# A change to a kernel

A Trainium2 kernel in raw Bass. Each change is traced through the code before it is run; then its result is given, and at the end why.

## The inputs

From the reference program:

~~~python
D_MODEL = 1024
BATCH = 1
SEQ = 1024
DEPTH = 1
D_MIX = D_MODEL
HEAD_DIM = 64
W_CONV = D_MIX // 4
W_SGU = D_MIX // 4
W_LRU = D_MIX // 2
H_CONV = W_CONV // HEAD_DIM
H_SGU = W_SGU // HEAD_DIM
H_LRU = W_LRU // HEAD_DIM
D_IN = 3 * W_CONV + 2 * W_SGU + 2 * W_LRU
CONV_A_WIDTH = 3
CONV_C_WIDTH = 4
CHUNK = 128
RGLRU_C = 8.0
N_EXPERTS = 32
TOP_K = 4
D_FF_EXPERT = D_MODEL
SWIGLU_LIMIT = 7.0
SWIGLU_ALPHA = 1.702
MOE_BLOCK = 128
N_MOD = 6
EPS = 1e-6
kernel_name = 'hybrid_conv_sgu_rglru_moe_adaln'
_drawn_inputs = setup_inputs
def setup_inputs(seed: int = 0) -> dict:
    key = jax.random.key(seed)
    ks = jax.random.split(key, 32)
    def nrm(k, shape, scale):
        return scale * jax.random.normal(k, shape, jnp.float32)
    u = jax.random.uniform(ks[16], (DEPTH, W_LRU), jnp.float32, minval=0.9, maxval=0.999)
    a0 = u ** (1.0 / RGLRU_C)
    rglru_lambda = jnp.log(a0) - jnp.log1p(-a0)
    return {
        'x': nrm(ks[0], (BATCH, SEQ, D_MODEL), 1.0),
        'c': nrm(ks[1], (BATCH, D_MODEL), 1.0),
        'norm1_g': 1.0 + nrm(ks[2], (DEPTH, D_MODEL), 0.02),
        'norm2_g': 1.0 + nrm(ks[3], (DEPTH, D_MODEL), 0.02),
        'w_ada': nrm(ks[4], (DEPTH, D_MODEL, N_MOD * D_MODEL), 0.2 * D_MODEL ** -0.5),
        'b_ada': nrm(ks[5], (DEPTH, N_MOD * D_MODEL), 0.02),
        'w_in': nrm(ks[6], (DEPTH, D_MODEL, D_IN), D_MODEL ** -0.5),
        'conv_a_w': nrm(ks[7], (DEPTH, CONV_A_WIDTH, W_CONV), CONV_A_WIDTH ** -0.5),
        'sgu_w': nrm(ks[8], (DEPTH, H_SGU, CHUNK, CHUNK), CHUNK ** -0.5),
        'sgu_b': 1.0 + nrm(ks[9], (DEPTH, H_SGU, CHUNK), 0.1),
        'sgu_ln_g': 1.0 + nrm(ks[10], (DEPTH, W_SGU), 0.02),
        'sgu_ln_b': nrm(ks[11], (DEPTH, W_SGU), 0.02),
        'conv_c_w': nrm(ks[12], (DEPTH, CONV_C_WIDTH, W_LRU), CONV_C_WIDTH ** -0.5),
        'conv_c_b': nrm(ks[13], (DEPTH, W_LRU), 0.02),
        'rglru_gate_w': nrm(ks[14], (DEPTH, 2, H_LRU, HEAD_DIM, HEAD_DIM), HEAD_DIM ** -0.5),
        'rglru_gate_b': nrm(ks[15], (DEPTH, 2, H_LRU, HEAD_DIM), 0.02),
        'rglru_lambda': rglru_lambda,
        'mix_norm_g': 1.0 + nrm(ks[17], (DEPTH, D_MIX), 0.02),
        'w_out': nrm(ks[18], (DEPTH, D_MIX, D_MODEL), D_MIX ** -0.5),
        'router_w': nrm(ks[19], (DEPTH, D_MODEL, N_EXPERTS), D_MODEL ** -0.5),
        'router_b': nrm(ks[20], (DEPTH, N_EXPERTS), 0.01),
        'expert_w1': nrm(ks[21], (DEPTH, N_EXPERTS, D_MODEL, 2 * D_FF_EXPERT), D_MODEL ** -0.5),
        'expert_b1': nrm(ks[22], (DEPTH, N_EXPERTS, 2 * D_FF_EXPERT), 0.01),
        'expert_w2': nrm(ks[23], (DEPTH, N_EXPERTS, D_FF_EXPERT, D_MODEL), D_FF_EXPERT ** -0.5),
        'expert_b2': nrm(ks[24], (DEPTH, N_EXPERTS, D_MODEL), 0.01),
        'final_norm_g': 1.0 + nrm(ks[25], (D_MODEL,), 0.02),
    }
def setup_inputs(seed=0):
    import zlib
    import numpy as np
    out = dict(_drawn_inputs(seed))
    spreads = {}
    factors = {'norm1_g': 7.444,
     'norm2_g': 5.266,
     'sgu_b': 5.975,
     'sgu_ln_g': 30.708,
     'sgu_ln_b': 33.997,
     'conv_c_b': 3.699,
     'rglru_gate_b': 8.0,
     'mix_norm_g': 8.0,
     'router_b': 7.367,
     'expert_b1': 25.751,
     'expert_b2': 64.0,
     'final_norm_g': 7.87}
    for name, (base, spread) in spreads.items():
        noise = np.random.default_rng([zlib.crc32(name.encode()), seed]).standard_normal(out[name].shape)
        drawn = base * np.exp(spread * noise) if base else spread * noise
        out[name] = __import__('jax').numpy.asarray(drawn.astype(out[name].dtype))
    for name, factor in factors.items():
        out[name] = (out[name] * factor).astype(out[name].dtype)
    return out
~~~

## The kernel

This version passes the check below. Parts that the changes do not touch are left out, as marked.

~~~python
import concourse.bass as bass
from concourse import mybir
from contextlib import ExitStack
P = 128
BANK = 512
def decoder_kernel(nc, x, c, norm1_g, norm2_g, w_ada, b_ada, w_in, conv_a_w, sgu_w, sgu_b, sgu_ln_g,
                   sgu_ln_b, conv_c_w, conv_c_b, gate_w, gate_b, lam, mix_g, w_out, router_w,
                   router_b, w1, b1, w2, b2, final_g, out):
    f32, f32r, bf16 = mybir.dt.float32, mybir.dt.float32r, mybir.dt.bfloat16
    i32, u32 = mybir.dt.int32, mybir.dt.uint32
    ALU, ACT, AX = mybir.AluOpType, mybir.ActivationFunctionType, mybir.AxisListType
    ds = bass.ds
    SEQ, D = x.shape[1], x.shape[2]
    TT, KT = SEQ // P, D // P
    E = router_w.shape[2]
    TOPK = 4
    FF = w2.shape[2]
# ... lines 18 to 25 left out
    NPASS = E + SEQ * TOPK // PASS
    NBLK = 2 * (NPASS + 1)
    KU = KT // 2
    UNIT = KU * BANK
    PADROW = SEQ
    mod_d = nc.dram_tensor("mod_d", (NMOD * D,), f32, kind="Internal").ap()
    x1_d = nc.dram_tensor("x1_d", (SEQ, D), f32, kind="Internal").ap()
# ... lines 33 to 38 stand in the diff
    outf = out[0]
    ctx = ExitStack()
    with ctx:
        def sb(name, shape, dt, where=ctx):
            return where.enter_context(nc.sbuf_tensor(name, shape, dt))
        def sem(name):
            return ctx.enter_context(nc.semaphore(name))
        rawA = sb("rawA", [P, 3, UNIT], f32)
        whi = sb("whi", [P, 3, KU, BANK], f32r)
        wlo = sb("wlo", [P, 3, KU, BANK], f32r)
        ident = sb("ident", [P, P], f32)
        idx_tab = sb("idx_tab", [P, NBLK], u32)
# ... lines 51 to 56 stand in the diff
        hTl = sb("hTl", [P, KT, SEQ], f32r, front)
        yT = sb("yT", [P, KT, SEQ], f32, front)
        T = sb("T", [P, 5, SEQ], f32, front)
# ... lines 60 to 94 left out
        dv = carve(TT * TOPK).rearrange("p (t k) -> p t k", k=TOPK)
        w4 = carve(TT * TOPK).rearrange("p (t k) -> p t k", k=TOPK)
# ... lines 97 to 112 left out
        sli = carve(TT * TOPK, i32)
        blki = carve(TT * TOPK, i32)
        remi = carve(TT * TOPK, i32)
        loci = carve(TT * TOPK, i32)
        pair = carve(TT * TOPK * 2, i32).rearrange("p (n c) -> p n c", c=2)
        tok = carve(TT, i32)
        pidi = carve(1, i32)
        pid = carve(1)
        pm = carve(4 * E).rearrange("p (a e) -> p a e", e=E)
        pcol = carve(4)
        pcoli = carve(2, i32)
        WdT = carve(P)
        assert tail0 <= KT * SEQ
        OH = T[:, 3, :].rearrange("p (n e) -> p n e", e=E)
        WOH = T[:, 4, :].rearrange("p (n e) -> p n e", e=E)
# ... lines 128 to 134 stand in the diff
        rawB = sb("rawB", [P, 3, UNIT], f32, held)
        whi3 = sb("whi3", [P, KU, BANK], f32r, held)
        wlo3 = sb("wlo3", [P, KU, BANK], f32r, held)
        b1s = sb("b1s", [P, 2, BANK], f32, held)
        back = ExitStack()
        xg = sb("xg", [P, 2, D], f32, back)
        xTh = sb("xTh", [P, 2, KT, P], f32r, back)
        xTl = sb("xTl", [P, 2, KT, P], f32r, back)
        HTh = sb("HTh", [P, 2, KT, P], f32r, back)
        HTl = sb("HTl", [P, 2, KT, P], f32r, back)
        g_sb = sb("g_sb", [P, 2, BANK], f32, back)
# ... lines 146 to 154 stand in the diff
        fa = sb("fa", [P, 3, D], f32, last)
        fsq = sb("fsq", [P, D], f32, last)
        fmod = sb("fmod", [P, 2, D], f32, last)
# ... lines 158 to 161 left out
        bk = [ctx.enter_context(nc.psum_tensor(f"bank{i}", [P, BANK], f32)) for i in range(8)]
# ... lines 163 to 165 left out
        s_used = sem("s_used")
# ... lines 167 to 205 left out
        s_o = sem("s_o")
# ... lines 207 to 215 left out
        s_g0 = sem("s_g0")
        s_g = sem("s_g")
        s_h2d = [sem("s_h2d0"), sem("s_h2d1")]
        s_pad = sem("s_pad")
# ... lines 220 to 223 left out
        s_r = sem("s_r")
        s_re = sem("s_re")
        s_rc = sem("s_rc")
        s_rk = sem("s_rk")
        s_wdt = sem("s_wdt")
        s_wdc = sem("s_wdc")
        s_b2 = sem("s_b2")
        s_b2m = sem("s_b2m")
        s_b2c = sem("s_b2c")
        s_b2d = [sem("s_b2d0"), sem("s_b2d1")]
        s_tab0 = sem("s_tab0")
        s_scat = sem("s_scat")
        s_tab = sem("s_tab")
        s_pt = sem("s_pt")
        s_ptl = sem("s_ptl")
        s_tabc = sem("s_tabc")
# ... lines 240 to 245 stand in the diff
        e_t = sem("e_t")
        e_g = sem("e_g")
# ... lines 248 to 250 left out
        e_H = sem("e_H")
# ... lines 252 to 254 left out
        e_xtp = sem("e_xtp")
        e_xth = sem("e_xth")
        e_xtl = sem("e_xtl")
# ... lines 258 to 263 stand in the diff
        e_go = sem("e_go")
        f_bc = sem("f_bc")
# ... lines 266 to 270 left out
        f_o = [sem(f"f_o{i}") for i in range(3)]
        e_end = sem("e_end")
# ... lines 273 to 278 stand in the diff
        MIX = ["S"] + [("L", j) for j in range(LJ // 2)] + [("C", j) for j in range(CJ)]
        order = [("ada", n, h) for n in range(4) for h in range(2)]
        rest = [("ada", n, h) for n in range(4, NMOD * D // BANK) for h in range(2)]
# ... lines 282 to 286 left out
        NF = len(order)
        ADA = [n for k, n, h in order if k == "ada" and h == 0]
# ... lines 289 to 313 left out
        HS = SEQ // 2
        def store_x1(eng, i):
            n, t = divmod(i, TT)
            eng.wait_ge(s_od, 4 * i + 4)
            eng.dma_start(x1_d[P * t:P * t + P, BANK * n:BANK * n + BANK], T[:, i % 2, BANK:2 * BANK])\
               .then_inc(s_x1[i % 2], 16)
        def store_h2(eng, t):
            eng.wait_ge(s_g, t + 1)
            eng.dma_start(h2_d[P * t:P * t + P, :], T[:, 2 + t % 2, :]).then_inc(s_h2d[t % 2], 16)
        def scatter(pool, blk):
            pool.indirect_dma_start(acc_d, bass.IndirectOffsetOnAxis(ap=idx_s[:, blk:blk + 1], axis=0),
# ... lines 325 to 330 stand in the diff
            return (wlo[:, v % 4] if v % 4 < 3 else wlo3[:, :, :]).rearrange("p k n -> p (k n)")
        ctx.enter_context(nc.allow_non_contiguous_dma(reason="small parameters, channels on partitions"))
        block = ctx.enter_context(nc.Block())
        @block.sync
        def _(eng):
            small = 0
            def load(dst, src):
                nonlocal small
                eng.dma_start(dst, src).then_inc(s_small, 16)
                small += 16
            def unit(u):
                kind, n, h = order[u]
                if u >= 3:
                    eng.wait_ge(s_used, u - 2)
                dst = rawA[:, u % 3, :].rearrange("p (k n) -> p k n", n=BANK)
                if kind == "mix":
                    at = 0
                    for s0, wd in columns(n):
                        src = w_in[0].rearrange("(k p) n -> p k n", p=P)[:, KU * h:KU * h + KU, s0:s0 + wd]
                        eng.dma_start(dst[:, :, at:at + wd], src).then_inc(s_raw[u % 3], 16)
# ... lines 351 to 383 left out
            for u in range(8, NF):
                unit(u)
                if u == 10:
# ... lines 387 to 392 left out
                    eng.dma_start(lng[:, 0, :], sgu_ln_g[0:1, :].to_broadcast([P, WC])).then_inc(s_lng, 16)
                    eng.dma_start(lng[:, 1, :], sgu_ln_b[0:1, :].to_broadcast([P, WC])).then_inc(s_lng, 16)
            eng.wait_ge(s_yl, KT)
            eng.wait_ge(s_ls, LJ + CJ)
            eng.wait_ge(s_adad[0], 16 * (NMOD * D // BANK // 2))
            eng.wait_ge(s_adad[1], 16 * (NMOD * D // BANK // 2))
# ... lines 399 to 411 left out
            for a, src in enumerate((mod_d[3 * D:4 * D].rearrange("(a n) -> a n", a=1),
                                     mod_d[4 * D:5 * D].rearrange("(a n) -> a n", a=1), norm2_g[0:1, :])):
                eng.dma_start(yT[:, a, :], src.to_broadcast([P, D])).then_inc(s_bc2, 16)
            eng.dma_start(rw, router_w[0].rearrange("(k p) e -> p k e", p=P)).then_inc(s_bc2, 16)
            eng.dma_start(rb, router_b[0:1, :].to_broadcast([P, E])).then_inc(s_bc2, 16)
            for i in range(2):
                eng.wait_ge(s_x1[i], 16 * TT)
            for t in range(TT):
                if t >= 2:
                    eng.wait_ge(s_g0, t - 1)
                    eng.wait_ge(s_sq2, t - 1)
                eng.dma_start(T[:, t % 2, :], x1_d[P * t:P * t + P, :]).then_inc(s_x2[t % 2], 16)
# ... lines 424 to 445 stand in the diff
                    ch, h = v // 2, v % 2
                    col = (ch % 2) * FF + (ch // 2) * BANK
                    w = w1[0, ds(e, 1)]
                else:
                    ch, h = (v - 8) % 2, (v - 8) // 2
                    col = ch * BANK
                    w = w2[0, ds(e, 1)]
                src = w.rearrange("a (k p) n -> p (a k) n", p=P)[:, KU * h:KU * h + KU, col:col + BANK]
                eng.dma_start(dst, src).then_inc(e_raw[v % 6], 16)
            def b1_chunk(e, ch):
# ... lines 456 to 482 stand in the diff
                            eng.wait_ge(e_t, 8 * p + 2 * (ch - 2) + 2)
                            b1_chunk(ex, ch)
                        if w in (11, 13):
                            ch = (w - 11) // 2
                            eng.wait_ge(e_t, 8 * p + 2 * (ch + 2) + 2)
                            b1_chunk(en, ch)
            eng.wait_ge(e_end, 3)
            for i in range(2):
                src = (mod_d[5 * D:6 * D].rearrange("(a n) -> a n", a=1), final_g.rearrange("(a n) -> a n", a=1))[i]
                eng.dma_start(fmod[:, i, :], src.to_broadcast([P, D])).then_inc(f_bc, 16)
            for t in range(TT):
# ... lines 494 to 496 left out
                eng.dma_start(fa[:, t % 3, :], acc_d[P * t:P * t + P, :]).then_inc(f_x[t % 3], 16)
# ... lines 498 to 506 left out
        def _(pool):
# ... lines 508 to 517 left out
            def power(dst, src, scale, done, step, n, e=1):
                pool.tensor_scalar(dst, src, scale, EPS, ALU.mult, ALU.add).then_inc(done, 1)
                pool.wait_ge(done, step + 1)
                pool.tensor_tensor(dst, dst, mhalf[:, 0:n], ALU.pow).then_inc(done, 1)
# ... lines 522 to 534 left out
            pool.wait_ge(s_g0, TT)
            pool.wait_ge(s_h2d[0], 16 * (TT // 2))
            pool.wait_ge(s_tp2, 2 * TT)
            pool.memset(T[:, 1, :], 0.0).then_inc(s_rc, 1)
            pool.memset(init_tab[:, :, 1], 0).then_inc(s_rc, 1)
            pool.iota(init_tab[:, :, 0], pattern=[[0, NBLK]], base=PADROW, channel_multiplier=1).then_inc(s_rc, 1)
            pool.iota(iotaEi, pattern=[[1, E]], base=0, channel_multiplier=0).then_inc(s_rc, 1)
            pool.iota(tok, pattern=[[P, TT]], base=0, channel_multiplier=1).then_inc(s_rc, 1)
            pool.iota(pidi, pattern=[[0, 1]], base=0, channel_multiplier=1).then_inc(s_rc, 1)
            pool.memset(onesb, 1.0).then_inc(s_rc, 1)
            pool.memset(onee, 1.0).then_inc(s_rc, 1)
            pool.wait_ge(s_rc, 8)
            pool.affine_select(out=Ub, in_=onesb, compare_op=ALU.is_gt, fill=0.0, base=0,
                               pattern=[[1, P]], channel_multiplier=-1).then_inc(s_rc, 1)
            pool.wait_ge(s_r, R_SLOT)
            pool.wait_ge(s_tab0, 16)
# ... lines 551 to 600 stand in the diff
                pool.wait_ge(f_a, t + 1)
                power(frs[:, t:t + 1], fss[:, t:t + 1], 1.0 / D, f_p, 2 * t, 1)
        @block.scalar
        def _(act):
            A = nc.scalar.activation
            tok_at = lambda t: slice(P * t, P * t + P)
            half = lambda h: slice(HS * h, HS * h + HS)
            def hi_unit(i):
                u = order.index(split[i])
                act.wait_ge(s_raw[u % 3], raw_count(u))
                if i >= 3:
# ... lines 612 to 614 left out
                    else:
                        act.wait_ge(s_o, 3 * TT)
                A(whi[:, i % 3].rearrange("p k n -> p (k n)"), rawA[:, u % 3, :], ACT.Copy).then_inc(s_hi, 1)
            def copy_group(q, dst):
                act.wait_ge(s_z, q + 1)
                A(dst, bk[q % 3][:, :], ACT.Copy).then_inc(s_ze, 1)
            act.wait_ge(s_par, 2)
            A(sp[:, 1, :], sp[:, 0, :], ACT.Exp, scale=-1.0).then_inc(s_sgc, 1)
            act.wait_ge(s_sgt, 1)
            A(sgW[:, :, :].rearrange("p h t -> p (h t)"), bk[7][:, :], ACT.Copy).then_inc(s_sgc, 1)
            rows = 0
            def stream(point):
                nonlocal rows
                for what in POINTS[point]:
# ... lines 629 to 631 left out
                    i, rows = rows, rows + 1
                    col = slice(BANK * ADA[i], BANK * ADA[i] + BANK)
                    if i >= 1:
                        act.wait_ge(s_adad[(i - 1) % 2], 16 * ((i - 1) // 2 + 1))
                    act.dma_start(modrow[0:1, 1, :], b_ada[0:1, col]).then_inc(s_brow[i % 2], 16)
                    act.wait_ge(s_adam, i + 1)
                    A(modrow[0:1, 0, :], bk[3][0:1, :], ACT.Copy).then_inc(s_adac, 1)
# ... lines 639 to 724 left out
            for j in range(CJ):
# ... lines 726 to 735 left out
                A(T[:, 3, :], T[:, 1, :], ACT.Copy, scale=caw[:, 2, j:j + 1]).then_inc(s_ca, 1)
# ... lines 737 to 740 left out
                A(T[:, 4, :], yT[:, j, :], ACT.Square).then_inc(s_ca, 1)
                act.wait_ge(s_ls, LJ + j + 1)
                A(ssq[:, j, :], bk[4][:, 0:TT], ACT.Copy).then_inc(s_ca, 1)
# ... lines 744 to 746 left out
            for k in range(KT):
                A(hTh[:, k, :], yT[:, k, :], ACT.Copy, scale=mixg[:, k:k + 1]).then_inc(s_yh, 1)
            for i in range(2 * TT):
                n, t = divmod(i, TT)
                act.wait_ge(s_o, 3 * i + 1)
# ... lines 752 to 758 left out
                A(T[:, i % 2, 0:BANK], bk[3 * (i % 2)][:, :], ACT.Copy, scale=rg[:, 0, t:t + 1]).then_inc(s_oa, 1)
# ... lines 760 to 762 left out
            for t in range(TT + 1):
                if t < TT:
# ... lines 765 to 767 left out
                    A(T[:, 4, :], T[:, t % 2, :], ACT.Square, accum_out=ss[:, t:t + 1]).then_inc(s_sq2, 1)
                if t >= 1:
                    for h in range(2):
                        q = 2 * (t - 1) + h
                        act.wait_ge(s_tp2, q + 1)
                        if h == 0 and t >= 3:
# ... lines 774 to 797 stand in the diff
                if w == 8 or w == 9:
                    act.wait_ge(e_unit, 6 * p + w - 3)
                elif w == 10:
                    act.wait_ge(e_main2, 4 * p + 2)
                elif w >= 0 and w % 2 == 0:
                    act.wait_ge(e_unit, 6 * p + w // 2 + 1)
                elif w >= 0:
                    act.wait_ge(e_main, 8 * p + w + 1)
                src = (rawA if v % 6 < 3 else rawB)[:, v % 3, :]
                A(unit_hi(v), src, ACT.Copy).then_inc(e_hi, 1)
            def x_hi(p, blk):
                for h in range(2):
                    j = 2 * blk + h
# ... lines 811 to 823 stand in the diff
                for v in range(12):
                    if v in (2, 6):
                        hi(p, v + 3)
                        i = (v - 2) // 4
                        for blk in blocks:
# ... lines 829 to 836 stand in the diff
                              ACT.Copy).then_inc(e_hth, inc)
# ... lines 838 to 861 stand in the diff
                act.wait_ge(f_d, 2 * t + 2)
                if t:
                    act.wait_ge(f_a, t)
                A(fsq[:, :], fx[:, t % 3, :], ACT.Square, accum_out=fss[:, t:t + 1]).then_inc(f_a, 1)
        @block.vector
        def _(dve):
# ... lines 868 to 873 left out
            def lo_unit():
# ... lines 875 to 877 left out
                V.tensor_tensor(wlo[:, lows % 3].rearrange("p k n -> p (k n)"), rawA[:, used % 3, :],
                                whi[:, lows % 3].rearrange("p k n -> p (k n)").bitcast(f32),
                                ALU.subtract).then_inc(s_used, 1)
# ... lines 881 to 1179 left out
            link(V.scalar_tensor_tensor(loci, remi, float(NBLK), blki, ALU.mult, ALU.add))
# ... lines 1181 to 1183 left out
            link(V.tensor_tensor(pm[:, 1, :], pm[:, 1, :], pm[:, 0, :], ALU.subtract))
# ... lines 1185 to 1187 left out
            link(V.scalar_tensor_tensor(pm[:, 2, :], pm[:, 2, :], 1.0, pm[:, 1, :], ALU.add, ALU.mult))
            link(V.tensor_reduce(pcol[:, 0:1], pm[:, 0, :], AX.X, ALU.add))
            link(V.tensor_reduce(pcol[:, 1:2], pm[:, 2, :], AX.X, ALU.add))
# ... lines 1191 to 1214 stand in the diff
                def bias(ch, blk):
                    dve.wait_ge(e_main, 8 * p + at(ch, blk))
                    dve.wait_ge(e_b1[ch % 2], 32 * p + 16 * (ch // 2 + 1))
                    i = ch // 2
                    if ch % 2 == 0:
                        dst = g_sb
                    else:
                        dst = u_sb
                    V.tensor_tensor(dst[:, blk, :], bk[2 * (ch % 2) + blk][:, :], b1s[:, ch % 2, :],
                                    ALU.add).then_inc(e_t, inc)
                for v in range(12):
# ... lines 1226 to 1231 stand in the diff
                    if v in (3, 7):
                        for blk in blocks:
                            dve.wait_ge(e_th, 4 * p + at(i, blk))
                            V.scalar_tensor_tensor(g_sb[:, blk, :], th[:, blk, :], 1.0, g_sb[:, blk, :],
                                                   ALU.add, ALU.mult).then_inc(e_gs, inc)
                    if v in (4, 8):
                        i -= 1
                        for blk in blocks:
                            bias(2 * i + 1, blk)
                            dve.wait_ge(e_t, 8 * p + at(2 * i + 1, blk))
                            V.tensor_scalar(u_sb[:, blk, :], u_sb[:, blk, :], LIMIT, -LIMIT, ALU.min,
                                            ALU.max).then_inc(e_u, inc)
                            dve.wait_ge(e_u, 4 * p + at(i, blk))
# ... lines 1245 to 1269 stand in the diff
                i = t % 3
                dve.wait_ge(f_x[i], 32 * (t // 3 + 1))
# ... lines 1272 to 1282 left out
        def _(pe):
# ... lines 1284 to 1289 left out
            def stream(point):
                nonlocal sums
                for what in POINTS[point]:
                    if what == "a":
                        pe.wait_ge(s_used, ada_unit[sums] + 1)
# ... lines 1295 to 1434 left out
            pe.wait_ge(s_r, R_MASK)
            pe.wait_ge(s_rc, 9)
# ... lines 1437 to 1445 left out
            pe.wait_ge(s_r, R_RANK)
            pe.wait_ge(s_b2, 16)
            for t in range(TT):
                if t:
                    pe.wait_ge(s_wdc, t)
                nc.tensor.transpose(bk[7][0:E, 0:P], Wd[:, t, :], ident[:, :]).then_inc(s_wdt, 1)
                pe.wait_ge(s_wdc, t + 1)
                for n in range(2):
                    i = 2 * t + n
                    if i >= 2:
                        pe.wait_ge(s_b2c, i - 1)
                    mm(bk[5 + n][:, :], WdT[0:E, :], b2s[:, BANK * n:BANK * n + BANK], start=True, stop=True)\
                        .then_inc(s_b2m, 1)
            def x_transpose(p, blk):
                pe.wait_ge(e_gat, 32 * p + 32)
                for hf in range(2):
                    if blk:
                        pe.wait_ge(e_xtl, 4 * p + hf + 1)
                    for k in range(4):
# ... lines 1465 to 1473 stand in the diff
                    dst = bk[2 * (ch % 2) + blk][:, :]
                    for k in range(KU):
                        cols = slice(BANK * k, BANK * k + BANK)
                        wh, wl = unit_hi(v)[:, cols], unit_lo(v)[:, cols]
                        mm(dst, ah[:, blk, k0 + k, :], wh, start=k0 + k == 0, stop=False)
                        mm(dst, ah[:, blk, k0 + k, :], wl, start=False, stop=False)
                        last = mm(dst, al[:, blk, k0 + k, :], wh, start=False, stop=end and k == KU - 1)
                    return last
                def hidden_transpose(i):
                    for blk in range(nb):
                        pe.wait_ge(e_H, 4 * p + at(i, blk))
                        if i:
                            pe.wait_ge(e_htl, 4 * p + at(0, blk))
                        for k in range(4):
                            last = nc.tensor.transpose(bk[6 + blk][:, P * k:P * k + P],
# ... lines 1489 to 1495 stand in the diff
                        if v < 8:
                            ch, h = v // 2, v % 2
                            if h == 0 and ch < 2:
                                pe.wait_ge(e_y, 4 * p + 2 * ch + 2)
                            elif h == 0:
                                pe.wait_ge(e_t, 8 * p + at(ch - 2, blk))
                            end = products(v, blk, xTh, xTl, ch, KU * h, h == 1)
                            if h:
                                end.then_inc(e_main, inc)
                        else:
                            ch, h = (v - 8) % 2, (v - 8) // 2
                            if h == 0:
                                pe.wait_ge(e_t, 8 * p + at(2 + ch, blk))
                            pe.wait_ge(e_htl, 4 * p + at(h, blk))
                            end = products(v, blk, HTh, HTl, ch, KU * h, h == 1)
                            if h:
# ... lines 1512 to 1531 stand in the diff
_OUTS = [((1, 1024, 1024), "float32")]
def kernel(**inputs):
# ... lines 1534 to 1539 left out
    for name in _INS:
        a = _np.ascontiguousarray(inputs[name])
        arrays[f"in_{name}_dram"] = a
        args.append(nc.dram_tensor(f"in_{name}_dram", a.shape, _mybir.dt.from_np(a.dtype), kind="ExternalInput").ap())
    for i, (shape, dtype) in enumerate(_OUTS):
        dt = _mybir.dt.from_np(_np.dtype(dtype))
        args.append(nc.dram_tensor(f"out_{i}_dram", shape, dt, kind="ExternalOutput").ap())
# ... lines 1547 to 1550 left out
~~~

## The check

Each version is built for the chip and then run in the instruction-level simulator with its race detector on. The run must end, and the outputs must be finite and agree with the reference within bounds. A version can fail by a data race, a semaphore race, a deadlock, NaN or inf, wrong values, a read of memory that it has not written, or a refusal by the build. The simulator fills memory that was never written with NaN and refuses most reads of bytes that still belong to an earlier tile. The race detector takes semaphore waits and drains, with what follows from them, as order. Queue order serves between TensorE's matmuls and transposes, except in the row-tile case below; on another engine it does not order a compute instruction's write after an earlier compute instruction's read, whatever the distance. It also counts as data races, when nothing orders them, two engines on one PSUM bank and 32-partition quadrant, reads included; two matmuls from different row tiles of one tiling mode into one bank and quadrant; and two Pool instructions in which different Q7 cores both read or both write the same 16 partitions, the cores being counted from each operand's start partition. A wait on an engine's compute instruction covers its earlier compute instructions. Most reads of SBUF or PSUM bytes last written under another tensor's name are refused, padding included.

## Change 1, to the kernel above

~~~diff
--- before.py
+++ after.py
@@ -33,6 +33,7 @@
     h2_d = nc.dram_tensor("h2_d", (SEQ + P, D), f32, kind="Internal").ap()
     acc_d = nc.dram_tensor("acc_d", (SEQ + P, D), f32, kind="Internal").ap()
     spare_d = nc.dram_tensor("spare_d", (SEQ + P, 2), f32, kind="Internal").ap()
+    zero_d = nc.dram_tensor("zero_d", (SEQ + P, 2), f32, kind="Internal").ap()
     slot_d = nc.dram_tensor("slot_d", (P * NBLK, 2), i32, kind="Internal").ap()
     pass_d = nc.dram_tensor("pass_d", (P, 2), i32, kind="Internal").ap()
     xf = x[0]
@@ -51,6 +52,10 @@
         wgt_tab = sb("wgt_tab", [P, NBLK], f32)
         pass_tab = sb("pass_tab", [1, 2 * P], i32)
         tiny = sb("tiny", [P, 3], f32)
+        idx_g = sb("idx_g", [P, 2], u32)
+        idx_s = sb("idx_s", [P, 2], u32)
+        wcur = sb("wcur", [P, 2], f32)
+        xpad = sb("xpad", [P, 2], f32)
         mhalf = sb("mhalf", [P, TT], f32)
         front = ExitStack()
         hTh = sb("hTh", [P, KT, SEQ], f32r, front)
@@ -128,7 +133,7 @@
         Wd = T[:, 2, 0:TT * E].rearrange("p (t e) -> p t e", e=E)
         init_tab = T[:, 2, 512:512 + 2 * NBLK].bitcast(i32).rearrange("p (b c) -> p b c", c=2)
         b2s = T[0:E, 0, :]
-        stage = yT[:, 0, :].rearrange("p (a n) -> p a n", a=2)
+        stage = T[:, 4, :].rearrange("p (a n) -> p a n", a=2)
         lng = T[:, 4, 0:2 * WC].rearrange("p (a n) -> p a n", a=2)
         front.close()
         held = ExitStack()
@@ -146,9 +151,6 @@
         u_sb = sb("u_sb", [P, 2, BANK], f32, back)
         th = sb("th", [P, 2, BANK], f32, back)
         y_sb = sb("y_sb", [P, 2, D], f32, back)
-        idx_g = sb("idx_g", [P, 2], u32, back)
-        idx_s = sb("idx_s", [P, 2], u32, back)
-        wcur = sb("wcur", [P, 2], f32, back)
         back.close()
         last = ExitStack()
         fx = sb("fx", [P, 3, D], f32, last)
@@ -240,6 +242,7 @@
         e_raw = [sem(f"e_raw{i}") for i in range(6)]
         e_hi = sem("e_hi")
         e_lo = sem("e_lo")
+        e_lop = sem("e_lop")
         e_unit = sem("e_unit")
         e_b1 = [sem("e_b10"), sem("e_b11")]
         e_main = sem("e_main")
@@ -258,6 +261,7 @@
         e_main2 = sem("e_main2")
         e_y = sem("e_y")
         e_idx = sem("e_idx")
+        e_w = sem("e_w")
         e_gat = sem("e_gat")
         e_scat = sem("e_scat")
         e_free = sem("e_free")
@@ -273,6 +277,7 @@
         SMALL = 16 * 19
         N_S, N_LD, N_LA, N_CD, N_CA = 5, 14, 11, 4, 3
         R_MASK, R_WD, R_RANK, R_SLOT, R_PASS = 7, 12, 24, 33, 44
+        POOL_UNITS = (5, 10)
         TERMS = 9
         PAR_DONE = 2 + 5 + (TERMS - 1) + 5
         ZEROED = 3
@@ -325,6 +330,11 @@
                                     y_sb[:, blk, :], None, compute_op=ALU.add).then_inc(e_scat, 16)
         def raw5(p, v):
             return 32 * p + 16 * (v // 6 + 1)
+        def lo_count(p, v):
+            if v % 12 in POOL_UNITS:
+                return e_lop, len(POOL_UNITS) * p + (len(POOL_UNITS) * (v // 12) + POOL_UNITS.index(v % 12) + 1)
+            before = sum(w % 12 not in POOL_UNITS for w in range(v + 1))
+            return e_lo, (12 - len(POOL_UNITS)) * p + before
         def unit_hi(v):
             return (whi[:, v % 4] if v % 4 < 3 else whi3[:, :, :]).rearrange("p k n -> p (k n)")
         def unit_lo(v):
@@ -424,22 +434,6 @@
                 if t >= 1:
                     store_h2(eng, t - 1)
             store_h2(eng, TT - 1)
-            eng.wait_ge(s_g0, TT)
-            eng.wait_ge(s_h2d[0], 16 * (TT // 2))
-            eng.wait_ge(s_h2d[1], 16 * (TT // 2))
-            eng.wait_ge(s_rc, ZEROED)
-            eng.dma_start(h2_d[SEQ:SEQ + P, :], T[:, 1, :]).then_inc(s_pad, 16)
-            eng.dma_start(acc_d[SEQ:SEQ + P, :], T[:, 1, :]).then_inc(s_pad, 16)
-            eng.dma_start(slot_d.rearrange("(p b) c -> p b c", p=P), init_tab).then_inc(s_tab0, 16)
-            eng.dma_start(b2s, b2[0]).then_inc(s_b2, 16)
-            eng.wait_ge(s_r, R_PASS)
-            eng.dma_start(pass_d, pcoli).then_inc(s_pt, 16)
-            eng.wait_ge(s_pt, 16)
-            eng.dma_start(pass_tab[0:1, :], pass_d.rearrange("p c -> (p c)").rearrange("(a n) -> a n", a=1))\
-               .then_inc(s_ptl, 16)
-            eng.wait_ge(s_scat, 16 * TT * TOPK)
-            eng.dma_start(T[:, 3, 0:2 * NBLK].bitcast(i32).rearrange("p (b c) -> p b c", c=2),
-                          slot_d.rearrange("(p b) c -> p b c", p=P)).then_inc(s_tab, 16)
             def w_unit(e, v):
                 dst = (rawA if v % 6 < 3 else rawB)[:, v % 3, :].rearrange("p (k n) -> p k n", n=BANK)
                 if v < 8:
@@ -456,27 +450,37 @@
                 col = (ch % 2) * FF + (ch // 2) * BANK
                 eng.dma_start(b1s[:, ch % 2, :], b1[0, ds(e, 1), col:col + BANK].to_broadcast([P, BANK]))\
                    .then_inc(e_b1[ch % 2], 16)
+            eng.wait_ge(s_used, NF)
+            eng.wait_ge(s_o, 6 * TT)
+            for v in range(6):
+                w_unit(0, v)
+            for ch in range(2):
+                b1_chunk(0, ch)
+            eng.wait_ge(s_g0, TT)
+            eng.wait_ge(s_h2d[0], 16 * (TT // 2))
+            eng.wait_ge(s_h2d[1], 16 * (TT // 2))
+            eng.wait_ge(s_rc, ZEROED)
+            eng.dma_start(h2_d[SEQ:SEQ + P, :], T[:, 1, :]).then_inc(s_pad, 16)
+            eng.dma_start(acc_d[SEQ:SEQ + P, :], T[:, 1, :]).then_inc(s_pad, 16)
+            eng.dma_start(zero_d.rearrange("(p c) b -> p (c b)", p=P), T[:, 1, 0:2 * (SEQ + P) // P]).then_inc(s_pad, 16)
+            eng.dma_start(slot_d.rearrange("(p b) c -> p b c", p=P), init_tab).then_inc(s_tab0, 16)
+            eng.dma_start(b2s, b2[0]).then_inc(s_b2, 16)
+            eng.wait_ge(s_r, R_PASS)
+            eng.dma_start(pass_d, pcoli).then_inc(s_pt, 16)
+            eng.wait_ge(s_pt, 16)
+            eng.dma_start(pass_tab[0:1, :], pass_d.rearrange("p c -> (p c)").rearrange("(a n) -> a n", a=1))\
+               .then_inc(s_ptl, 16)
+            eng.wait_ge(s_scat, 16 * TT * TOPK)
+            eng.dma_start(T[:, 3, 0:2 * NBLK].bitcast(i32).rearrange("p (b c) -> p b c", c=2),
+                          slot_d.rearrange("(p b) c -> p b c", p=P)).then_inc(s_tab, 16)
             eng.wait_ge(s_ptl, 16)
-            eng.wait_ge(s_used, NF)
-            e0 = eng.value_load(pass_tab[0:1, 0:1], min_val=0, max_val=E - 1)
-            for v in range(3):
-                w_unit(e0, v)
-            eng.wait_ge(s_tabc, 2)
-            eng.wait_ge(s_b2d[0], 16 * TT)
-            eng.wait_ge(s_b2d[1], 16 * TT)
-            eng.wait_ge(s_b2m, 2 * TT)
-            eng.wait_ge(s_pad, 32)
-            for v in range(3, 6):
-                w_unit(e0, v)
-            for ch in range(2):
-                b1_chunk(e0, ch)
             with eng.Fori(0, NPASS) as p:
                 nb = eng.value_load(pass_tab[0:1, ds(2 * p + 1, 1)], min_val=0, max_val=2)
                 with eng.If(nb > 0):
                     ex = eng.value_load(pass_tab[0:1, ds(2 * p, 1)], min_val=0, max_val=E - 1)
                     en = eng.value_load(pass_tab[0:1, ds(2 * p + 2, 1)], min_val=0, max_val=E - 1)
                     for w in range(6, 18):
-                        eng.wait_ge(e_lo, 12 * p + (w - 5))
+                        eng.wait_ge(*lo_count(p, w - 6))
                         w_unit(ex if w < 12 else en, w % 12)
                         if w in (7, 9):
                             ch = (w - 3) // 2
@@ -551,50 +555,70 @@
             for n in range(TT * TOPK):
                 pool.indirect_dma_start(slot_d, bass.IndirectOffsetOnAxis(ap=loci[:, n:n + 1].bitcast(u32), axis=0),
                                         pair[:, n, :], None).then_inc(s_scat, 16)
-            pool.wait_ge(s_tabc, 2)
-            pool.wait_ge(s_b2d[0], 16 * TT)
-            pool.wait_ge(s_b2d[1], 16 * TT)
-            pool.wait_ge(s_b2m, 2 * TT)
-            pool.wait_ge(s_pad, 32)
-            pool.wait_ge(s_ptl, 16)
-            pool.sem_inc(e_free, 1)
             def gather(blk):
                 pool.indirect_dma_start(xg[:, blk, :], None, h2_d,
                                         bass.IndirectOffsetOnAxis(ap=idx_g[:, blk:blk + 1], axis=0))\
                     .then_inc(e_gat, 16)
+            def lo(p, v):
+                pool.wait_ge(e_hi, 12 * p + v + 1)
+                pool.tensor_tensor(unit_lo(v), (rawA if v % 6 < 3 else rawB)[:, v % 3, :], unit_hi(v).bitcast(f32),
+                                   ALU.subtract).then_inc(e_lop, 1)
+            pool.wait_ge(s_tabc, 2)
+            pool.wait_ge(s_pad, 48)
             pool.tensor_copy(idx_g[:, :], idx_tab[:, 0:2]).then_inc(e_idx, 1)
             pool.wait_ge(e_idx, 1)
             gather(0)
             gather(1)
+            for i in range(2):
+                if i:
+                    pool.wait_ge(e_scat, 16)
+                pool.indirect_dma_start(spare_d, bass.IndirectOffsetOnAxis(ap=idx_tab[:, NBLK - 1:NBLK], axis=0),
+                                        wgt_tab[:, NBLK - 2:NBLK], None).then_inc(e_scat, 16)
+            pool.wait_ge(e_scat, 32)
+            pool.wait_ge(s_b2d[0], 16 * TT)
+            pool.wait_ge(s_b2d[1], 16 * TT)
+            pool.wait_ge(s_ptl, 16)
             with pool.Fori(0, NPASS) as p:
                 nb = pool.value_load(pass_tab[0:1, ds(2 * p + 1, 1)], min_val=0, max_val=2)
+                nbn = pool.value_load(pass_tab[0:1, ds(2 * p + 3, 1)], min_val=0, max_val=2)
                 with pool.If(nb > 0):
                     pool.wait_ge(e_xtp, 4 * p + 4)
                     pool.wait_ge(e_gat, 32 * p + 32)
                     pool.tensor_copy(idx_g[:, :], idx_tab[:, ds(2 * p + 2, 2)]).then_inc(e_idx, 1)
-                    pool.tensor_copy(idx_s[:, :], idx_tab[:, ds(2 * p, 2)]).then_inc(e_idx, 1)
-                    pool.tensor_copy(wcur[:, :], wgt_tab[:, ds(2 * p, 2)]).then_inc(e_idx, 1)
-                    pool.wait_ge(e_idx, 3 * p + 4)
+                    pool.wait_ge(e_idx, p + 2)
                     pool.sem_inc(e_go, 1)
                     gather(0)
-                    gather(1)
+                    with pool.If(nbn == 2):
+                        gather(1)
+                    with pool.If(nbn < 2):
+                        pool.indirect_dma_start(xpad[:, :], None, zero_d,
+                                                bass.IndirectOffsetOnAxis(ap=idx_g[:, 1:2], axis=0))\
+                            .then_inc(e_gat, 16)
+                    lo(p, POOL_UNITS[0])
+                    pool.wait_ge(e_scat, 32 * p + 32)
+                    pool.sem_inc(e_free, 1)
+                    pool.tensor_copy(idx_s[:, :], idx_tab[:, ds(2 * p, 2)]).then_inc(e_w, 1)
+                    pool.tensor_copy(wcur[:, :], wgt_tab[:, ds(2 * p, 2)]).then_inc(e_w, 1)
+                    lo(p, POOL_UNITS[1])
                 with pool.If(nb == 2):
+                    pool.wait_ge(e_w, 2 * p + 2)
                     pool.wait_ge(e_y, 4 * p + 4 + 3)
                     pool.sem_inc(e_go, 1)
                     scatter(pool, 0)
                     pool.wait_ge(e_y, 4 * p + 4 + 4)
                     pool.sem_inc(e_go, 1)
                     scatter(pool, 1)
-                    pool.wait_ge(e_scat, 32 * p + 32)
-                    pool.sem_inc(e_free, 1)
                 with pool.If(nb == 1):
-                    pool.indirect_dma_start(spare_d, bass.IndirectOffsetOnAxis(ap=idx_s[:, 1:2], axis=0),
-                                            wcur[:, :], None).then_inc(e_scat, 16)
+                    pool.wait_ge(e_w, 2 * p + 2)
                     pool.wait_ge(e_y, 4 * p + 4 + 4)
                     pool.sem_inc(e_go, 1)
                     scatter(pool, 0)
-                    pool.wait_ge(e_scat, 32 * p + 32)
-                    pool.sem_inc(e_free, 1)
+                    pool.indirect_dma_start(spare_d, bass.IndirectOffsetOnAxis(ap=idx_s[:, 1:2], axis=0),
+                                            wcur[:, :], None).then_inc(e_scat, 16)
+                with pool.If(nb > 0):
+                    with pool.If(nbn == 0):
+                        pool.wait_ge(e_scat, 32 * p + 64)
+                        pool.sem_inc(e_go, 1)
             pool.memset(tiny[:, 0:1], 0.0).then_inc(e_end, 1)
             pool.wait_ge(e_end, 3)
             for t in range(TT):
@@ -774,24 +798,6 @@
                             act.wait_ge(s_lgm, t - 2)
                         A(h2T[(t - 1) % 2][:, 4 * h:4 * h + 4, :], bk[q % 4][:, :].rearrange("p (k s) -> p k s", s=P),
                           ACT.Copy).then_inc(s_tc2, 1)
-            act.wait_ge(s_r, 1)
-            A(w4.rearrange("p t k -> p (t k)"), dv.rearrange("p t k -> p (t k)"), ACT.Exp).then_inc(s_re, 1)
-            for t in range(TT):
-                act.wait_ge(s_wdt, t + 1)
-                if t:
-                    act.wait_ge(s_b2m, 2 * t)
-                A(WdT[0:E, :], bk[7][0:E, 0:P], ACT.Copy).then_inc(s_wdc, 1)
-                for n in range(2):
-                    i = 2 * t + n
-                    act.wait_ge(s_b2m, i + 1)
-                    if i >= 2:
-                        act.wait_ge(s_b2d[i % 2], 16 * (i // 2))
-                    if i == 0:
-                        act.wait_ge(s_g, TT)
-                    A(stage[:, i % 2, :], bk[5 + n][:, :], ACT.Copy).then_inc(s_b2c, 1)
-                    act.wait_ge(s_b2c, i + 1)
-                    act.dma_start(acc_d[P * t:P * t + P, BANK * n:BANK * n + BANK], stage[:, i % 2, :])\
-                       .then_inc(s_b2d[i % 2], 16)
             def hi(p, v):
                 act.wait_ge(e_raw[v % 6], raw5(p, v))
                 w = v - 4
@@ -811,13 +817,30 @@
                     act.wait_ge(e_xtp, 4 * p + j + 1)
                     A(xTh[:, blk, 4 * h:4 * h + 4, :], bk[4 + h][:, :].rearrange("p (k s) -> p k s", s=P),
                       ACT.Copy).then_inc(e_xth, 1)
-            act.wait_ge(s_o, 6 * TT)
+            act.wait_ge(s_r, 1)
+            A(w4.rearrange("p t k -> p (t k)"), dv.rearrange("p t k -> p (t k)"), ACT.Exp).then_inc(s_re, 1)
+            for t in range(TT):
+                if t in (1, 3, 5):
+                    if t == 1:
+                        act.wait_ge(s_o, 6 * TT)
+                    hi(0, t // 2)
+                act.wait_ge(s_wdt, t + 1)
+                if t:
+                    act.wait_ge(s_b2m, 2 * t)
+                A(WdT[0:E, :], bk[7][0:E, 0:P], ACT.Copy).then_inc(s_wdc, 1)
+                for n in range(2):
+                    i = 2 * t + n
+                    act.wait_ge(s_b2m, i + 1)
+                    if i >= 2:
+                        act.wait_ge(s_b2d[i % 2], 16 * (i // 2))
+                    A(stage[:, i % 2, :], bk[5 + n][:, :], ACT.Copy).then_inc(s_b2c, 1)
+                    act.wait_ge(s_b2c, i + 1)
+                    act.dma_start(acc_d[P * t:P * t + P, BANK * n:BANK * n + BANK], stage[:, i % 2, :])\
+                       .then_inc(s_b2d[i % 2], 16)
             act.sem_inc(e_y, 4)
-            for v in range(3):
-                hi(0, v)
             x_hi(0, 0)
             x_hi(0, 1)
-            def body(p, nb):
+            def body(p, nb, nbn):
                 inc = 3 - nb
                 at = lambda i, blk: 2 * i + (blk + 1) * inc
                 blocks = range(nb)
@@ -829,8 +852,8 @@
                             act.wait_ge(e_g, 4 * p + at(i, blk))
                             A(th[:, blk, :], g_sb[:, blk, :], ACT.Tanh, scale=ALPHA / 2).then_inc(e_th, inc)
                         continue
-                    if v in (5, 10):
-                        i = 0 if v == 5 else 1
+                    if v in (7, 9):
+                        i = 0 if v == 7 else 1
                         for blk in blocks:
                             act.wait_ge(e_htp, 4 * p + at(i, blk))
                             A(HTh[:, blk, 4 * i:4 * i + 4, :], bk[6 + blk][:, :].rearrange("p (k s) -> p k s", s=P),
@@ -838,24 +861,29 @@
                     if v == 8:
                         x_hi(p + 1, 0)
                     if v == 11:
-                        x_hi(p + 1, 1)
                         y_out(p, 0, nb)
+                        with act.If(nbn == 2):
+                            x_hi(p + 1, 1)
+                        with act.If(nbn < 2):
+                            act.wait_ge(e_xth, 4 * p + 6)
+                            act.sem_inc(e_xth, 2)
                     hi(p, v + 3)
                 y_out(p, 1, nb)
             def y_out(p, ch, nb):
                 inc = 3 - nb
                 for blk in range(nb):
                     act.wait_ge(e_main2, 4 * p + 2 * ch + (blk + 1) * inc)
-                    act.wait_ge(e_idx, 3 * p + 4)
+                    act.wait_ge(e_w, 2 * p + 2)
                     act.wait_ge(e_free, p + 1)
                     A(y_sb[:, blk, BANK * ch:BANK * ch + BANK], bk[2 * ch + blk][:, :], ACT.Copy,
                       scale=wcur[:, blk:blk + 1]).then_inc(e_y, inc)
             with act.Fori(0, NPASS) as p:
                 nb = act.value_load(pass_tab[0:1, ds(2 * p + 1, 1)], min_val=0, max_val=2)
+                nbn = act.value_load(pass_tab[0:1, ds(2 * p + 3, 1)], min_val=0, max_val=2)
                 with act.If(nb == 2):
-                    body(p, 2)
+                    body(p, 2, nbn)
                 with act.If(nb == 1):
-                    body(p, 1)
+                    body(p, 1, nbn)
             A(tiny[:, 1:2], mhalf[:, 0:1], ACT.Copy).then_inc(e_end, 1)
             act.wait_ge(e_end, 3)
             for t in range(TT):
@@ -1191,24 +1219,26 @@
             link(V.tensor_scalar(pcol[:, 0:1], pcol[:, 0:1], float(E - 1), None, ALU.min))
             link(V.tensor_copy(pcoli, pcol[:, 0:2]))
             assert r == R_PASS, r
+            def lo(p, v):
+                if v % 12 in POOL_UNITS:
+                    return
+                dve.wait_ge(e_hi, 12 * p + v + 1)
+                V.tensor_tensor(unit_lo(v), (rawA if v % 6 < 3 else rawB)[:, v % 3, :], unit_hi(v).bitcast(f32),
+                                ALU.subtract).then_inc(e_lo, 1)
+            for v in range(3):
+                lo(0, v)
             dve.wait_ge(s_tab, 16)
             st = T[:, 3, 0:2 * NBLK].rearrange("p (b c) -> p b c", c=2)
             V.tensor_copy(idx_tab[:, :], st[:, :, 0].bitcast(u32)).then_inc(s_tabc, 1)
             V.tensor_copy(wgt_tab[:, :], st[:, :, 1]).then_inc(s_tabc, 1)
-            def lo(p, v):
-                dve.wait_ge(e_hi, 12 * p + v + 1)
-                V.tensor_tensor(unit_lo(v), (rawA if v % 6 < 3 else rawB)[:, v % 3, :], unit_hi(v).bitcast(f32),
-                                ALU.subtract).then_inc(e_lo, 1)
             def x_lo(p, blk):
                 for h in range(2):
                     dve.wait_ge(e_xth, 4 * p + 2 * blk + h + 1)
                     V.tensor_tensor(xTl[:, blk, 4 * h:4 * h + 4, :], bk[4 + h][:, :].rearrange("p (k s) -> p k s", s=P),
                                     xTh[:, blk, 4 * h:4 * h + 4, :].bitcast(f32), ALU.subtract).then_inc(e_xtl, 1)
-            for v in range(3):
-                lo(0, v)
             x_lo(0, 0)
             x_lo(0, 1)
-            def body(p, nb):
+            def body(p, nb, nbn):
                 inc = 3 - nb
                 at = lambda i, blk: 2 * i + (blk + 1) * inc
                 blocks = range(nb)
@@ -1226,6 +1256,8 @@
                     i = v // 4
                     if v in (2, 6):
                         for blk in blocks:
+                            if i:
+                                dve.wait_ge(e_H, 4 * p + at(0, blk))
                             bias(2 * i, blk)
                             dve.wait_ge(e_t, 8 * p + at(2 * i, blk))
                             V.tensor_scalar(g_sb[:, blk, :], g_sb[:, blk, :], LIMIT, None, ALU.min).then_inc(e_g, inc)
@@ -1245,25 +1277,30 @@
                             dve.wait_ge(e_gs, 4 * p + at(i, blk))
                             V.scalar_tensor_tensor(u_sb[:, blk, :], u_sb[:, blk, :], 1.0, g_sb[:, blk, :],
                                                    ALU.add, ALU.mult).then_inc(e_H, inc)
-                    if v in (5, 10):
-                        i = 0 if v == 5 else 1
+                    if v in (7, 9):
+                        i = 0 if v == 7 else 1
                         for blk in blocks:
                             dve.wait_ge(e_hth, 4 * p + at(i, blk))
                             V.tensor_tensor(HTl[:, blk, 4 * i:4 * i + 4, :],
                                             bk[6 + blk][:, :].rearrange("p (k s) -> p k s", s=P),
                                             HTh[:, blk, 4 * i:4 * i + 4, :].bitcast(f32), ALU.subtract)\
                                 .then_inc(e_htl, inc)
-                    if v == 9:
+                    if v == 10:
                         x_lo(p + 1, 0)
                     if v == 11:
-                        x_lo(p + 1, 1)
+                        with dve.If(nbn == 2):
+                            x_lo(p + 1, 1)
+                        with dve.If(nbn < 2):
+                            dve.wait_ge(e_xtl, 4 * p + 6)
+                            dve.sem_inc(e_xtl, 2)
                     lo(p, v + 3)
             with dve.Fori(0, NPASS) as p:
                 nb = dve.value_load(pass_tab[0:1, ds(2 * p + 1, 1)], min_val=0, max_val=2)
+                nbn = dve.value_load(pass_tab[0:1, ds(2 * p + 3, 1)], min_val=0, max_val=2)
                 with dve.If(nb == 2):
-                    body(p, 2)
+                    body(p, 2, nbn)
                 with dve.If(nb == 1):
-                    body(p, 1)
+                    body(p, 1, nbn)
             V.tensor_copy(tiny[:, 2:3], mhalf[:, 0:1]).then_inc(e_end, 1)
             dve.wait_ge(f_bc, 32)
             def total(t):
@@ -1465,9 +1502,10 @@
                         last = nc.tensor.transpose(bk[4 + hf][:, P * k:P * k + P],
                                                    xg[:, blk, P * (4 * hf + k):P * (4 * hf + k) + P], ident[:, :])
                     last.then_inc(e_xtp, 1)
+            pe.wait_ge(s_b2c, 2 * TT)
             x_transpose(0, 0)
             x_transpose(0, 1)
-            def body(p, nb):
+            def body(p, nb, nbn):
                 inc = 3 - nb
                 at = lambda i, blk: 2 * i + (blk + 1) * inc
                 def products(v, blk, ah, al, ch, k0, end):
@@ -1489,7 +1527,7 @@
                                                        u_sb[:, blk, P * k:P * k + P], ident[:, :])
                         last.then_inc(e_htp, inc)
                 for v in range(12):
-                    pe.wait_ge(e_lo, 12 * p + v + 1)
+                    pe.wait_ge(*lo_count(p, v))
                     if v == 0:
                         pe.wait_ge(e_xtl, 4 * p + 4)
                     for blk in range(nb):
@@ -1512,20 +1550,25 @@
                                 end.then_inc(e_main2, inc)
                         if h == 0 and blk == nb - 1:
                             end.then_inc(e_unit, 1)
-                    if v == 4:
+                    if v == 5:
                         hidden_transpose(0)
                     if v == 7:
                         x_transpose(p + 1, 0)
-                    if v == 9:
+                    if v == 8:
                         hidden_transpose(1)
                     if v == 10:
-                        x_transpose(p + 1, 1)
+                        with pe.If(nbn == 2):
+                            x_transpose(p + 1, 1)
+                        with pe.If(nbn < 2):
+                            pe.wait_ge(e_xtp, 4 * p + 6)
+                            pe.sem_inc(e_xtp, 2)
             with pe.Fori(0, NPASS) as p:
                 nb = pe.value_load(pass_tab[0:1, ds(2 * p + 1, 1)], min_val=0, max_val=2)
+                nbn = pe.value_load(pass_tab[0:1, ds(2 * p + 3, 1)], min_val=0, max_val=2)
                 with pe.If(nb == 2):
-                    body(p, 2)
+                    body(p, 2, nbn)
                 with pe.If(nb == 1):
-                    body(p, 1)
+                    body(p, 1, nbn)
 _INS = ("x", "c", "norm1_g", "norm2_g", "w_ada", "b_ada", "w_in", "conv_a_w", "sgu_w", "sgu_b", "sgu_ln_g",
         "sgu_ln_b", "conv_c_w", "conv_c_b", "rglru_gate_w", "rglru_gate_b", "rglru_lambda", "mix_norm_g",
         "w_out", "router_w", "router_b", "expert_w1", "expert_b1", "expert_w2", "expert_b2", "final_norm_g")
~~~

### Trace

1. Hunks in order.
 - `zero_d` is added in DRAM.
 - `idx_g`, `idx_s`, `wcur` move from the `back` stack to the kernel-long one, and `xpad` is added.
 - `stage` moves from `yT[:, 0]` to `T[:, 4]`.
 - Semaphores `e_lop` and `e_w` are added, with `POOL_UNITS` and `lo_count`.
 - SP: units 0..5 and b1 chunks 0, 1 of expert 0 load early. The `value_load` of `e0` goes, a `zero_d` fill is added (s_pad now reaches 48), and the loop waits on `lo_count`.
 - Pool: the first gathers come earlier, two dummy scatters replace the first `e_free` increment, the wait on `s_ptl` moves behind the gathers, and units 5 and 10 of lo run here. The second gather is conditional.
 - ACT: the b2 loop interleaves `hi(0, 0..2)`. HTh copies move to v 7 and 9, and `x_hi(p+1, 1)` depends on `nbn`.
 - DVE: `lo(0, 0..2)` runs before `s_tab`, HTl moves to 7 and 9, x_lo to 10, and a wait on e_H is new.
 - PE: a wait on `s_b2c` is new, and hidden transposes move to v 5 and 8.

2. `lo_count`. p=0: v=0 gives e_lo 1, v=4 gives 5, v=5 gives e_lop 1, v=6 gives e_lo 6, v=10 gives e_lop 2, v=11 gives e_lo 10. DVE makes 3 increments before the loop and 10 per trip, since `lo(p, v+3)` returns for 5 and 10. Pool makes 2 per trip. At p=1, v=0 the wait is e_lo 11, which is unit 12. The counts match.

3. Is the Pool write of `unit_lo(5)` = wlo[:, 1] ordered after PE's read of unit 1? `hi(p, 5)` waits e_main 8p+2, and Pool waits e_hi 12p+6. Unit 10 uses wlo[:, 2]: `hi(p, 10)` waits e_unit 6p+4, which is unit 6. Both hold. Two SBUF inputs and an SBUF output are within Pool's reach.

4. Do the trips deadlock? PE v=5 needs Pool's lo(5), which needs ACT's `hi(p, 5)` at v=2 and the gather wait e_xtp 4p+4, already met. ACT v=7 needs the transpose after PE v=5, which needs e_H from DVE v=4. PE v=8 needs e_htl from DVE v=7. ACT v=9 needs the transpose after PE v=8. PE v=10 needs Pool's lo(10), behind e_scat 32p+32 (the previous trip's scatters) and `hi(p, 10)` at ACT v=7. PE's second x transpose needs x_lo at DVE v=10, reached after PE unit 8. No cycle appears.

5. Scatter counts. The prelude gives e_scat 32 and each trip adds 32, so at trip p the wait 32p+32 covers trip p-1 in full. At p=0 it is met at once. y_out's waits e_free p+1 and e_w 2p+2 are met in the same trip. wcur is rewritten only after trip p-1's e_y 4(p-1)+8, so ACT's reads are over.

6. Skipped second blocks. With nbn<2, PE waits e_xtp 4p+6 and adds 2, ACT and DVE do likewise, and each counter reaches 4p+8. The `xpad` gather keeps e_gat at 32 per trip. `zero_d`: 1152·2 = 2304 elements = 128·18, and the source is `T[:, 1, 0:18]`. Pool waits s_pad 48 before using it. The pad indices are 1024..1151, in range.

7. DVE's `bias(2)` writes g_sb at v=6, with HTl(0) now behind it. The former order of g_sb's last read came through e_hth. The new `dve.wait_ge(e_H, 4 * p + at(0, blk))` supplies it. u_sb at v=8 is covered by e_hth at v=7.

8. PSUM. x_transpose(0, 0) writes bk4 and bk5, and bk5 was read by ACT for b2. `pe.wait_ge(s_b2c, 2 * TT)` closes that.

9. `stage` on `T[:, 4]` shares bytes with WOH. ACT writes it after s_b2m 1, so after R_RANK = 24. Whether DVE reads WOH after link 24 lies in left-out lines. Early `b1s` and `xg` likewise overlie hTl, and the position of the carved tables is left out. No verdict rests on these.

10. The removed waits on `s_ptl` need following. Who reads `pass_tab`? All five engines, by `value_load(pass_tab[0:1, ds(2 * p + 1, 1)]...)`. It is written by SP's DMA from `pass_d`, which increments s_ptl. Pool waits `s_ptl` before its loop, and SP before its own. PE, ACT and DVE have no wait on it in the printed code before theirs.

11. How were those three ordered before? Pool waited `s_ptl` and only then issued gather(0). PE's x_transpose waits e_gat 32, ACT's x_hi waits e_xtp, and DVE's x_lo waits e_xth. So s_ptl flowed to all three through the gather.

12. Does that chain survive? The new Pool order is `pool.wait_ge(s_tabc, 2)`, `pool.wait_ge(s_pad, 48)`, copy, gather(0), gather(1), dummy scatters, and only then `pool.wait_ge(s_ptl, 16)`. e_gat 32 therefore no longer implies s_ptl.

13. Does s_tabc imply it by another way? s_tabc follows DVE's wait on s_tab, SP's load of the slot table. SP issues that load after issuing the `pass_tab` load, but between them it waits only on s_scat. `eng.wait_ge(s_ptl, 16)` stands after it. The Trainium skill's DMA page states that DMAs from one issuing engine do not complete in FIFO order, and that only the completion semaphore's full count shows the data has landed. So s_tab says nothing about `pass_tab`.

14. Other routes. The expert-0 weight loads that feed `hi(0, 0..2)` are issued before the `pass_tab` load. s_b2c, s_b2d, s_r and s_pad all come from work not behind s_ptl. The first Pool signal after s_ptl is e_go or e_idx inside the loop, later than the other engines' first `value_load`. On DVE, the lines from `assert r == R_PASS` to its Fori are all printed and hold no such wait. ACT's run from its first `s_r` wait to Fori has none outside what is shown. PE has left-out lines only before the b2 loop.

15. At p=0 DVE passes x_lo(0, 1) and reads `pass_tab[0:1, 1]` while the DMA write to those bytes is unordered. In time the transfer has probably landed long before, so values would likely be right, but the detector counts order, not time.

16. Weighing. Counts, slots and the wait graph hold, and steps 9's overlaps stay open. The loss of s_ptl is fixed in the printed order: PE, ACT and DVE read `pass_tab` with no semaphore behind its DMA write. The forecast is a data race on `pass_tab` in SBUF, at the first `value_load` of those engines.

Verdict before the run: it fails with a data race (chance of passing: 21 in 100).

### Result

The version passed the check.

## Why change 1 passed

A near version failed with a data race:

~~~text
PsumBankConflict: PSUM bank conflict (core 0): Activation READ(bank5) and the earlier PE WRITE(bank5) both use PSUM bank 5, partitions 0-31, and nothing orders them: the earlier instruction is PE instruction #1616 and engine Activation is only synchronized with PE instructions through #1607.
Prior Instruction I-5287 :  PE Matmult out=[dt.float32@bank5_set+384:[[512, 128], [1, 128]]] in=[dt.float32@ident_set:[[128, 128], [1, 128]], dt.float32@xg_set+896:[[2048, 128], [1, 128]]] start_tensor_calc=True stop_tensor_calc=True is_transpose=True tile_size=(128, 128) tile_position=(0, 0)  update:S[e_xtp]++1
[cut]
~~~

From that version to this one (the hunks that bear on the fault; 6 others are left out):

~~~diff
--- before.py
+++ after.py
@@ -1496,4 +1503,5 @@
                                                    xg[:, blk, P * (4 * hf + k):P * (4 * hf + k) + P], ident[:, :])
                     last.then_inc(e_xtp, 1)
+            pe.wait_ge(s_b2c, 2 * TT)
             x_transpose(0, 0)
             x_transpose(0, 1)
~~~

The place most easily broken was PSUM bank 5. Before the change, `gather(0)` stood behind Pool's waits on `s_b2d`, so PE's `x_transpose(0, 0)`, which waits `e_gat` 32, followed all of ACT's b2 copies. The change issues the gathers before those waits. `pe.wait_ge(s_b2c, 2 * TT)` restores the order: all 16 copies of banks 5 and 6 are done before PE writes bank 5.

The near version lacks that line. Its message names a PE transpose of `xg_set+896` into `bank5_set+384`, which is `x_transpose(0, 0)` at `hf` = 1, `k` = 3, against an ACT read of bank 5 synchronized only through PE #1607. That read is likely `A(stage[:, i % 2, :], bk[5 + n][:, :], ACT.Copy)` at `n` = 0. The deciding rule, in the message and the PSUM page: two engines on one bank and quadrant need an order.

`pass_tab` holds as well. SP issues its load before the slot-table load. DVE waits the latter's full `s_tab`, and Pool, PE and ACT follow through `s_tabc`, `e_gat` and `e_xtp`. The check's sentence on waits speaks of compute instructions only; likely the order it used is that of the two loads on the same SP queue. On the chip (not run), the DMA page supports the same order: the 128-partition load uses 16 engines, and each increment lands after that engine's earlier writes.

The trace in hindsight. Step 13 went wrong: "So s_tab says nothing about `pass_tab`." It took "not FIFO" as a complete answer without working out the engine counts. The page's warning concerns a later DMA on few engines behind an earlier one on many. Here the later DMA is `slot_d.rearrange("(p b) c -> p b c", p=P)`, with outer dimension 128 on both sides, so k = 16. Each of the 16 increments is strongly ordered after all earlier writes of its SDMA engine, and the `pass_tab` load precedes it on the same SP queue. Steps 15 and 16 inherit the error; the facts of step 14 hold, but it passes over `s_tab` on the word of step 13.

Step 10 calls the waits on `s_ptl` removed; Pool's was moved and SP's kept. Step 12 is right that `e_gat` 32 no longer follows Pool's `s_ptl` wait, but another order remains. Step 8 found the real bank-5 risk and its closing line, though not that the moved gathers created it. The fault forecast, a race on `pass_tab`, is not in the passing version.

To carry over. When a change moves a gather ahead of waits, list what those waits protected downstream, PSUM banks included. Before calling a lost DMA wait a race, check whether a later DMA from the same queue that uses all 16 engines is waited in full.
